# A change to a kernel

A Trainium2 kernel in raw Bass for eight cores. Each change is traced through the code before it is run; then its result is given, and at the end why.

## The inputs

From the reference program:

~~~python
D_MODEL = 1024
BATCH = 1
SEQ = 1024
DEPTH = 1
N_HEADS_A = 16
N_KV_A = 2
HEAD_DIM_A = 64
GROUP_A = N_HEADS_A // N_KV_A
CMP_BLOCK = 32
CMP_STRIDE = 16
CMP_HIDDEN = 128
SEL_BLOCK = 64
SEL_TOPK = 16
WINDOW = 512
Q_BLOCK = 128
N_HEADS_R = 4
KEY_DIM_R = 128
VAL_DIM_R = 256
RET_CHUNK = 128
D_FF = ((8 * D_MODEL + 767) // 768) * 256
ROPE_THETA = 10000.0
EPS = 1e-6
NEG = -1e30
BIG = 1e9
W_Q_A = N_HEADS_A * HEAD_DIM_A
W_KV_A = 3 * 2 * N_KV_A * HEAD_DIM_A
W_G_A = 3 * N_HEADS_A
W_Q_R = N_HEADS_R * KEY_DIM_R
W_K_R = N_HEADS_R * KEY_DIM_R
W_V_R = N_HEADS_R * VAL_DIM_R
W_G_R = N_HEADS_R * VAL_DIM_R
W_MERGE = 2 * D_MODEL
IN_WIDTHS = (W_Q_A, W_KV_A, W_G_A, W_Q_R, W_K_R, W_V_R, W_G_R, W_MERGE)
IN_SPLITS = tuple(int(v) for v in np.cumsum(IN_WIDTHS)[:-1])
N_IN = sum(IN_WIDTHS)
kernel_name = "nsa_retention_gated_hybrid_block"
_drawn_inputs = setup_inputs
def setup_inputs(seed: int = 0) -> dict:
    key = jax.random.key(seed)
    ks = jax.random.split(key, 20)
    f32 = jnp.float32
    L = DEPTH
    nrm = lambda k, shape, s: jax.random.normal(k, shape, f32) * s
    gain = lambda k: 1.0 + 0.1 * jax.random.normal(k, (L, D_MODEL), f32)
    cmp_in = CMP_BLOCK * HEAD_DIM_A
    return {
        "x": jax.random.normal(ks[0], (BATCH, SEQ, D_MODEL), f32),
        "g_pre_mix": gain(ks[1]),
        "w_in": nrm(ks[2], (L, D_MODEL, N_IN), D_MODEL ** -0.5),
        "cmp_pos_k": nrm(ks[3], (L, CMP_BLOCK, HEAD_DIM_A), 0.1),
        "cmp_w1_k": nrm(ks[4], (L, cmp_in, CMP_HIDDEN), cmp_in ** -0.5),
        "cmp_w2_k": nrm(ks[5], (L, CMP_HIDDEN, HEAD_DIM_A), CMP_HIDDEN ** -0.5),
        "cmp_pos_v": nrm(ks[6], (L, CMP_BLOCK, HEAD_DIM_A), 0.1),
        "cmp_w1_v": nrm(ks[7], (L, cmp_in, CMP_HIDDEN), cmp_in ** -0.5),
        "cmp_w2_v": nrm(ks[8], (L, CMP_HIDDEN, HEAD_DIM_A), CMP_HIDDEN ** -0.5),
        "w_branch_a": nrm(ks[9], (L, N_HEADS_A * HEAD_DIM_A, D_MODEL), (N_HEADS_A * HEAD_DIM_A) ** -0.5),
        "w_branch_b": nrm(ks[10], (L, N_HEADS_R * VAL_DIM_R, D_MODEL), (N_HEADS_R * VAL_DIM_R) ** -0.5),
        "w_out": nrm(ks[11], (L, D_MODEL, D_MODEL), D_MODEL ** -0.5),
        "g_post_mix": gain(ks[12]),
        "g_pre_ffn": gain(ks[13]),
        "w_ffn_gate": nrm(ks[14], (L, D_MODEL, D_FF), D_MODEL ** -0.5),
        "w_ffn_up": nrm(ks[15], (L, D_MODEL, D_FF), D_MODEL ** -0.5),
        "w_ffn_down": nrm(ks[16], (L, D_FF, D_MODEL), D_FF ** -0.5),
        "g_post_ffn": gain(ks[17]),
    }
def setup_inputs(seed=0):
    import zlib
    import numpy as np
    out = dict(_drawn_inputs(seed))
    spreads = {}
    factors = {'cmp_pos_k': 8.0}
    for name, (base, spread) in spreads.items():
        noise = np.random.default_rng([zlib.crc32(name.encode()), seed]).standard_normal(out[name].shape)
        drawn = base * np.exp(spread * noise) if base else spread * noise
        out[name] = __import__('jax').numpy.asarray(drawn.astype(out[name].dtype))
    for name, factor in factors.items():
        out[name] = (out[name] * factor).astype(out[name].dtype)
    return out
~~~

## The kernel

This version passes the check below. Parts that the changes do not touch are left out, as marked.

~~~python
from contextlib import ExitStack
import concourse.bass as bass
from concourse import mybir
F32 = mybir.dt.float32
FR = mybir.dt.float32r
ALU = mybir.AluOpType
ACT = mybir.ActivationFunctionType
AX = mybir.AxisListType
P = 128
CORES = 8
S = 1024
D = 1024
KC = D // P
CH = S // P
# ... lines 15 to 18 left out
DH = 64
# ... lines 20 to 26 left out
FCH = FF // 256
# ... lines 28 to 30 left out
BLOCK = 2048
B_KV, B_KR, B_KW, B_QA, B_GATE, B_QR, B_VR, B_FILL = 0, 2, 4, 5, 9, 10, 12, 16
FILLERS = ("gate",) * 2 + ("merge",) * 4 + ("b",) * 2
N_FILL, FIRST_B = len(FILLERS), FILLERS.index("b")
B_WA = B_FILL + 2 * N_FILL
B_WO, B_FFN = B_WA + 4, B_WA + 8
# ... lines 37 to 39 left out
NB = B_FFN + 3 * FCH
B_W1 = NB
ATT_SPLITS = range(B_FILL + 4, B_WA + 3)
POOL_SPLITS = [B_QA + 2, B_FILL + 1, B_FILL + 2, B_FILL + 3, *ATT_SPLITS, B_FFN + 2, *DOWN[:-3]]
WHOLE = (B_WO, B_WO + 1)
BLOCK_WIDTH = {b: KC * 48 if b == B_GATE else BLOCK for b in range(NB)}
DVE_HI = list(ATT_SPLITS)[1::2]
JOIN = {B_WO: 6, B_WO + 1: 7, B_WO + 2: 8}
SLOT, _round = list(range(6)), [0, 1, 2, 3]
for _b in range(6, NB):
    SLOT.append(JOIN[_b] if _b in JOIN else _round.pop(0))
    _round.append(SLOT[-1])
SLOT_USE = [SLOT[:b + 1].count(SLOT[b]) for b in range(NB)]
# ... lines 53 to 56 left out
C_ID = 48
C_MASK = C_ID + P
N_MASK = 2 * P + DH
C_W2K, C_W2V = C_MASK + N_MASK, C_MASK + N_MASK + P
# ... lines 61 to 63 left out
N_CONST = C_DEC + RH * P
def layer(nc, xt_d, x_d, w_d, const_d, rope_d, pad_d, gain_d, out_d):
    with ExitStack() as ctx:
        def sem(name):
            return ctx.enter_context(nc.semaphore(name))
        def tile(scope, name, shape, dt=F32):
            return scope.enter_context(nc.sbuf_tensor(name, [P, *shape], dt))
# ... lines 71 to 77 left out
        const = tile(ctx, "const_table", [N_CONST])
# ... lines 79 to 85 left out
        ident = const[:, C_ID:C_ID + P]
# ... lines 87 to 116 left out
        w1 = [tile(sc2a, f"cmp_w1_{c}", [BLOCK]) for c in "kv"]
# ... lines 118 to 121 left out
        kk = tile(sc2, "sel_k_hi_twice", [KV, S], FR)
        kkw = tile(sc2, "win_cmp_k_hi_twice", [KV, NWIN * P + DH], FR)
        klo = tile(sc2, "sel_k_lo_pad", [KV, S], FR)
        klw = tile(sc2, "win_cmp_k_lo_pad", [KV, NWIN * P + DH], FR)
        kch, kcl = kkw[:, :, NWIN * P:], klw[:, :, NWIN * P:]
        maskr = tile(sc2, "masks_r", [N_MASK], FR)
        identr = tile(sc2, "ident_r", [P], FR)
        gates = tile(sc2, "gates", [3 * HEADS])
        sc2b = ExitStack()
        kcs = tile(sc2b, "cmp_in_k", [KV, 16 * CPITCH])
        vcs = tile(sc2b, "cmp_in_v", [KV, 16 * CPITCH])
        qrow = tile(sc2b, "q_rows", [D])
        qt = tile(sc2b, "q_rope_part", [HALF])
        qrr = tile(sc2b, "ret_q_rows", [RH * P])
        GH = tile(sc2b, "ret_state_pre_hi", [KC, P], FR)
        GL = tile(sc2b, "ret_state_pre_lo", [KC, P], FR)
        vo = tile(sc2b, "ret_v_own", [2, DV])
        Rf = tile(sc2b, "ret_state", [2, DV])
        im = tile(sc2b, "ret_inner", [RH * P])
        qdT = tile(sc2b, "ret_q_T", [RH * P])
        kT = tile(sc2b, "ret_k_T", [RH * P])
        hb = tile(sc2b, "cmp_bias", [2])
        hid = tile(sc2b, "cmp_hidden", [2, KV * NCMP])
# ... lines 145 to 158 stand in the diff
        sco = ExitStack()
        vS = tile(sco, "sel_v_hi_lo", [CH, KV, P], FR)
        vW = tile(sco, "win_v_hi_lo", [NWIN, KV, P], FR)
        vC = tile(sco, "cmp_v_hi_lo", [KV, P], FR)
        sco.close()
        scb.close()
        scg = ExitStack()
        glog = tile(scg, "ret_gate", [D])
        scg.close()
        sc4 = ExitStack()
        turned = [(tile(sc4, f"rows_T_hi{i}", [KC, P], FR), tile(sc4, f"rows_T_lo{i}", [KC, P], FR)) for i in range(2)]
        slots += weight_slots(sc4, "late", 1)
        gain = tile(sc4, "gain_rows", [3, D])
        mixT = tile(sc4, "mix_T", [4, P])
        tile(sc4, "left_free", [256])
        tile(sc4, "gates_and_branches_in_place", [4 * D])
        slots += weight_slots(sc4, "last", 2)
# ... lines 176 to 192 left out
        w1_loaded = [sem("cmp_w1_k_loaded"), sem("cmp_w1_v_loaded")]
        block_hi, block_hi_dve = sem("block_hi"), sem("block_hi_dve")
        block_lo, block_lo_pool = sem("block_lo"), sem("block_lo_pool")
        multiplied = sem("blocks_multiplied")
# ... lines 197 to 207 left out
        def n_mult(b):
            return b - 4
        def load_sp(sp, b):
            before = earlier(b)
            if before is not None and before < 5:
                sp.wait_ge(*((kv_done, CH) if before < B_KR else (kr_done, CH)))
            elif before is not None:
                sp.wait_ge(multiplied, n_mult(before))
            if b == B_WO:
                sp.wait_ge(multiplied, n_mult(B_FILL + 2 * FIRST_B - 1))
            elif b in JOIN:
                sp.wait_ge(att_s, 2 * HEADS)
            sp.dma_start(raw_of(b), w_d[b, :, 0:BLOCK_WIDTH[b]]).then_inc(raw_loaded[SLOT[b]], 16)
        def split_act(act, b):
            act.wait_ge(raw_loaded[SLOT[b]], 16 * SLOT_USE[b])
            nc.scalar.activation(split_of(b)[0], raw_of(b), ACT.Copy).then_inc(block_hi, 1)
        def half_split_act(act, b, half):
# ... lines 225 to 227 left out
            done = nc.scalar.activation(split_of(b)[0][:, at], raw_of(b)[:, at], ACT.Copy)
# ... lines 229 to 233 left out
        def wait_hi(engine, b):
            if b in DVE_HI:
                engine.wait_ge(block_hi_dve, DVE_HI.index(b) + 1)
            else:
                engine.wait_ge(block_hi, sum(e not in DVE_HI and e not in WHOLE for e in range(b + 1)))
# ... lines 239 to 255 left out
        def split_dve(dve, b):
            wait_hi(dve, b)
            hi, lo = split_of(b)
            nc.vector.tensor_tensor(lo, raw_of(b), hi.bitcast(F32), ALU.subtract).then_inc(block_lo, 1)
# ... lines 260 to 263 left out
        def project_pe(pe, out, xh, xl, b, n, per, k0=0, k1=KC, wait=True, count=True):
            for k in range(k0, k1):
# ... lines 266 to 273 left out
                if count and r == per - 1:
                    mm.then_inc(multiplied, 1)
# ... lines 276 to 325 left out
        def x_hi_act(act, c, first=False):
# ... lines 327 to 332 left out
            nc.scalar.activation(x_of(c)[0][:, k], xt[:, c % 2, k], ACT.Copy).then_inc(x_hi, 1)
# ... lines 334 to 341 left out
        def keys_hi_act(act, c):
# ... lines 343 to 345 left out
            nc.scalar.activation(kph[:, c % 2, :], key_rows(c), ACT.Copy).then_inc(kp_hi, 1)
        def rows_hi_act(act, c):
            if c >= 1:
                act.wait_ge(g_done, KC * c)
            nc.scalar.activation(xsh[:], xr[:, c % 2, :], ACT.Copy).then_inc(xs_hi, 1)
        def stage1_act(act):
# ... lines 352 to 355 left out
            nc.scalar.activation(split_of(0)[0][:, 0:BLOCK // 2], raw_of(0)[:, 0:BLOCK // 2], ACT.Copy).then_inc(first_hi, 1)
            x_hi_act(act, 0)
            act.wait_ge(raw_loaded[0], 16)
            nc.scalar.activation(split_of(0)[0][:, BLOCK // 2:], raw_of(0)[:, BLOCK // 2:], ACT.Copy).then_inc(block_hi, 1)
            for b in (1, 2, 3):
                split_act(act, b)
# ... lines 362 to 364 left out
            for c in range(CH):
# ... lines 366 to 370 left out
                for dst, at in ((vs, 2 * P), (vcr, 3 * P), (rows, 0)):
                    w = 2 * P if dst is rows else P
                    done = nc.scalar.activation(dst[:, c, :], ps[:, c % 2, at:at + w], ACT.Copy, scale=rstd[:, c:c + 1])
# ... lines 374 to 382 left out
                for h in range(RH):
                    at = slice(h * P, (h + 1) * P)
                    nc.scalar.activation(key_rows(c)[:, at], ps[:, 3 + c % 2, at], ACT.Copy,
                                         scale=kscale[:, c, h:h + 1]).then_inc(kr_out, 1)
                if c >= WIN0:
                    act.wait_ge(kw_done, c - WIN0 + 1)
                    nc.scalar.activation(wrows[:, :, c - WIN0, :], ps[:, 2, 0:2 * P].rearrange("p (a n) -> p a n", a=2), ACT.Copy,
# ... lines 390 to 396 left out
                if c in (1, 3):
                    split_act(act, B_KW if c == 1 else B_QA)
# ... lines 399 to 407 left out
        def x_scale_dve(dve, c):
# ... lines 409 to 412 left out
            decay = const[:, C_DK + RH * c:C_DK + RH * (c + 1)]
# ... lines 414 to 419 left out
        def state_dve(dve, c):
            for f in range(KC):
                i = KC * c + f
                dve.wait_ge(g_done, i + 1)
                g = const[:, C_GT + f:C_GT + f + 1]
# ... lines 425 to 436 left out
        def stage1_dve(dve):
# ... lines 438 to 446 left out
            for b in (1, 2, 3):
                split_dve(dve, b)
# ... lines 449 to 451 left out
            for c in range(CH):
# ... lines 453 to 466 left out
                if c in (1, 3):
                    split_dve(dve, B_KW if c == 1 else B_QA)
# ... lines 469 to 485 left out
        def x_gain_pool(pool, c, first=False):
# ... lines 487 to 491 left out
            g = const[:, C_GT + k.start:C_GT + k.stop].unsqueeze(2).to_broadcast([P, k.stop - k.start, P])
# ... lines 493 to 513 left out
        def stage1_sp(sp):
            def x_turned(c, k, loaded):
                sp.dma_start(xt[:, c % 2, k], xt_d[c, :, k.start * P:k.stop * P].rearrange("p (k n) -> p k n", n=P)).then_inc(loaded, 16)
            def x_rows(c):
                sp.dma_start(xr[:, c % 2, :], x_d[c * P:(c + 1) * P, :]).then_inc(xr_loaded[c % 2], 16)
            sp.dma_start(const[:, 0:C_ID], const_d[:, 0:C_ID]).then_inc(gains_loaded, 16)
            x_turned(0, x_part(0, True), x_first_loaded)
            sp.dma_start(raw_of(0)[:, 0:BLOCK // 2], w_d[0, :, 0:BLOCK // 2]).then_inc(first_loaded, 16)
            x_turned(0, x_part(0, False), xt_loaded[0])
            sp.dma_start(raw_of(0)[:, BLOCK // 2:], w_d[0, :, BLOCK // 2:]).then_inc(raw_loaded[0], 16)
            for b in (1, 2, 3):
                load_sp(sp, b)
            x_turned(1, x_part(1, False), xt_loaded[1])
            x_rows(0)
            sp.dma_start(rope[:], rope_d).then_inc(rope_loaded, 16)
            x_rows(1)
            sp.dma_start(const[:, C_ID:], const_d[:, C_ID:]).then_inc(consts_loaded, 16)
            for c in range(2, CH):
                sp.wait_ge(x_lo, x_n(c - 2))
                x_turned(c, x_part(c, False), xt_loaded[c % 2])
                sp.wait_ge(xs_lo, c - 1)
                x_rows(c)
                if c == 2:
                    load_sp(sp, 4)
                    load_sp(sp, 5)
        qa_out, gate_out, qr_out = sem("q_out"), sem("gate_out"), sem("ret_q_out")
        q_roped, qr_roped = sem("q_roped"), sem("ret_q_roped")
        t_done, t_act, t_dve = sem("turned"), sem("turned_act"), sem("turned_dve")
        pads_set, c2_set = sem("pads_set"), sem("stage2_consts_set")
        gs_hi, gs_lo = sem("ret_pre_hi"), sem("ret_pre_lo")
        cmp_pos, cmp_hb, cmp_hid, cmp_kv, cmp_out, cmp_lo = (
            sem("cmp_positions"), sem("cmp_bias"), sem("cmp_hidden"), sem("cmp_kv"), sem("cmp_kv_out"), sem("cmp_k_lo"))
# ... lines 546 to 555 left out
        def turn_pe(pe, i, sources):
# ... lines 557 to 561 left out
            for j, src in enumerate(sources):
                mm = nc.tensor.transpose(ps[:, t_bank(i), j * P:(j + 1) * P], src, ident)
# ... lines 564 to 566 left out
        def values_pe(pe, h):
# ... lines 568 to 574 left out
            project_pe(pe, ps[:, vr_bank(h), 0:DV], XH, XL, B_VR + h, DV, 8, count=False)
        def state_values_pe(pe, h):
            pe.wait_ge(gs_lo, h + 1)
            project_pe(pe, ps[:, vr_bank(h), DV:2 * DV], GH, GL, B_VR + h, DV, 8, wait=False)
        def hidden_of(t):
            return ps[:, t, 0:KV * (NCMP + 2)].rearrange("p (v n) -> p v n", v=KV)
        def mlp_pe(pe, t):
            pe.wait_ge(qa_out, t + 1)
            pe.wait_ge(w1_loaded[t], 16)
# ... lines 584 to 586 left out
            src = (kcs, vcs)[t]
            for j in range(16):
                at = 2 * j % 16 * CPITCH + j // 8
                mm = nc.tensor.matmul(hidden_of(t), w1[t][:, j * P:(j + 1) * P], src[:, :, at:at + NCMP + 2],
# ... lines 591 to 610 left out
        Q_BANKS, CMP_BANK = (2, 0), 1
        def turn_q_pe(pe, g):
            pe.wait_ge(q_roped, g + 1)
            pe.wait_ge(*((gate_out, 1) if g == 0 else (cmp_hid, 1)))
            for j in range(4):
                mm = nc.tensor.transpose(ps[:, Q_BANKS[g], j * P:(j + 1) * P],
                                         qrow[:, (4 * g + j) * P:(4 * g + j + 1) * P], ident)
            mm.then_inc(tq_done, 1)
        def stage2_pe(pe):
# ... lines 620 to 623 left out
            for g in range(2):
                pe.wait_ge(kv_out, OWN + g)
                project_pe(pe, ps[:, g, :], XH, XL, B_QA + 2 * g, HALF, 4)
# ... lines 627 to 656 left out
            nc.tensor.matmul(ps[:, CMP_BANK, 0:KV * NCMP], const[:, C_W2K:C_W2K + P], hid[:, 0, :], start=True, stop=True)
            for v in range(KV):
                mm = nc.tensor.matmul(ps[0:NCMP, CMP_BANK, 256 + v * DH:256 + (v + 1) * DH],
                                      hid[:, 1, v * NCMP:(v + 1) * NCMP], const[:, C_W2V:C_W2V + DH], start=True, stop=True)
# ... lines 661 to 673 left out
        def turned_keys_act(act, i):
            hi, _, at, w = turned_keys(i)
            act.wait_ge(t_done, i + 1)
            for v in range(KV):
                half = slice(64 * v, 64 * v + 64)
                done = nc.scalar.activation(hi[half, v, at], ps[half, t_bank(i), 0:w], ACT.Copy)
# ... lines 680 to 694 left out
        def turned_cmp_act(act, i):
            act.wait_ge(t_done, i + 1)
            nc.scalar.activation(turned_cmp(i)[:, 0], by_offset(i, slice(0, 64)), ACT.Copy).then_inc(t_act, 1)
# ... lines 698 to 700 left out
        def state_split_act(act, h):
            if h >= 1:
                act.wait_ge(multiplied, n_mult(B_VR + h - 1))
            else:
                act.wait_ge(g_added, KC * OWN)
            nc.scalar.activation(GH[:], G[:, :, h * P:(h + 1) * P], ACT.Copy).then_inc(gs_hi, 1)
# ... lines 707 to 709 left out
        def value_out_act(act, h):
            act.wait_ge(multiplied, n_mult(B_VR + h))
            if h >= 2:
                act.wait_ge(o_done, h - 1)
            nc.scalar.activation(vo[:, h % 2, :], ps[:, vr_bank(h), 0:DV], ACT.Copy, scale=rs_own).then_inc(vo_out, 1)
# ... lines 715 to 717 left out
        def hidden_act(act, t):
            act.wait_ge(cmp_mlp, t + 1)
            nc.scalar.activation(hb[:, t:t + 1], hidden_of(t)[:, 0, NCMP + 1:NCMP + 2], ACT.Copy).then_inc(cmp_hb, 1)
# ... lines 721 to 723 left out
        def o_out_act(act, h):
            act.wait_ge(o_done, h + 1)
            nc.scalar.activation(ret[:, h, :], ps[:, O_BANKS[h], 0:DV], ACT.Copy).then_inc(o_out, 1)
        def stage2_act(act):
            for b in range(B_QA + 1, B_GATE + 1):
                split_act(act, b)
# ... lines 730 to 732 left out
            act.wait_ge(multiplied, n_mult(B_QA + 1))
            act.wait_ge(aq_scale, 1)
            nc.scalar.activation(qrow[:, 0:HALF], ps[:, 0, :], ACT.Copy, scale=aqscale[:]).then_inc(qa_out, 1)
            split_act(act, B_QR)
            act.wait_ge(multiplied, n_mult(B_QA + 3))
            nc.scalar.activation(qrow[:, HALF:D], ps[:, 1, :], ACT.Copy, scale=aqscale[:]).then_inc(qa_out, 1)
            split_act(act, B_QR + 1)
# ... lines 740 to 742 left out
            split_act(act, B_VR)
            act.wait_ge(multiplied, n_mult(B_GATE))
            nc.scalar.activation(gates[:], ps[:, 2, 0:48], ACT.Copy, scale=rs_own).then_inc(gate_out, 1)
            state_split_act(act, 0)
            act.wait_ge(multiplied, n_mult(B_QR + 1))
            act.wait_ge(q_scale, 1)
            for h in range(RH):
                at = slice(h * P, (h + 1) * P)
                nc.scalar.activation(qrr[:, at], ps[:, 3, at], ACT.Copy, scale=qscale[:, h:h + 1]).then_inc(qr_out, 1)
            split_act(act, B_VR + 1)
            turned_keys_act(act, T_KW0)
            turned_keys_act(act, T_KW1)
            act.wait_ge(t_done, T_K + 1)
            nc.scalar.activation(kT[:, 0:256], ps[:, t_bank(T_K), 0:256], ACT.Copy).then_inc(t_act, 1)
            value_out_act(act, 0)
            state_split_act(act, 1)
            split_act(act, B_VR + 2)
            value_out_act(act, 1)
            state_split_act(act, 2)
            hidden_act(act, 0)
            act.wait_ge(t_done, T_Q + 1)
            nc.scalar.activation(qdT[:, 0:256], ps[:, t_bank(T_Q), 0:256], ACT.Copy).then_inc(t_act, 1)
            turned_q_act(act, 0)
            split_act(act, B_VR + 3)
# ... lines 767 to 775 stand in the diff
            nc.scalar.activation(kch[:, :, 0:NCMP], ps[:, CMP_BANK, 0:KV * NCMP].rearrange("p (v n) -> p v n", v=KV), ACT.Copy)\
                .then_inc(cmp_out, 1)
            nc.scalar.activation(vC[0:NCMP, :, 0:DH], ps[0:NCMP, CMP_BANK, 256:256 + P].rearrange("p (v n) -> p v n", v=KV),
                                 ACT.Copy).then_inc(cmp_out, 1)
            o_out_act(act, 0)
            o_out_act(act, 1)
            split_act(act, B_FILL + 2)
            value_out_act(act, 3)
            exp_act(act, 0, 0)
            exp_act(act, 0, 1)
            o_out_act(act, 2)
            split_act(act, B_FILL + 3)
            exp_act(act, 1, 0)
            o_out_act(act, 3)
            exp_act(act, 1, 1)
        def turned_q_act(act, g):
# ... lines 792 to 802 stand in the diff
                src = ps[64 * a:64 * a + 64, Q_BANKS[g], :].rearrange("p (h n) -> p h n", h=4)
                done = nc.vector.tensor_tensor(q2[64:128, 8 * g + a:8 * g + 8:2, :], src,
                                               q2[0:64, 8 * g + a:8 * g + 8:2, :].bitcast(F32), ALU.subtract)
            done.then_inc(q_lo, 1)
        def stats_dve(dve, h):
            dve.wait_ge(o_out, h + 1)
            nc.vector.bn_stats(bst[:, h, :], ret[:, h, :]).then_inc(bn, 1)
        def stage2_dve(dve):
            split_dve(dve, B_QA + 1)
            split_dve(dve, B_QA + 3)
            split_dve(dve, B_GATE)
            turned_keys_dve(dve, T_KS0)
            turned_cmp_dve(dve, T_KC0)
            turned_cmp_dve(dve, T_VC0)
            for t, x in enumerate((kcs, vcs)):
                pos = const[:, C_POS + 16 * t:C_POS + 16 * (t + 1)].rearrange("p (n r) -> p r n", n=2)
                for v in range(KV):
                    spare = x[0:64, v, :].rearrange("p (r e n) -> p r e n", e=2, n=CPITCH)[:, :, :, NCMP + 1:]
                    for e in range(2):
                        done = nc.vector.tensor_copy(spare[:, :, e, :], pos[64 * e:64 * e + 64])
                done.then_inc(cmp_pos, 1)
            split_dve(dve, B_QR)
            split_dve(dve, B_QR + 1)
# ... lines 826 to 834 stand in the diff
            turned_keys_dve(dve, T_KW1)
            dve.wait_ge(t_act, T_K + 1)
            nc.vector.tensor_copy(kT[:, 256:512], ps[:, t_bank(T_K), 256:512]).then_inc(t_dve, 1)
            state_out_dve(dve, 0)
            state_split_dve(dve, 1)
            split_dve(dve, B_VR + 2)
            for t in (klo, klw):
                nc.vector.memset(t[64:128].bitcast(F32), 0.0).then_inc(pads_set, 1)
            state_out_dve(dve, 1)
            state_split_dve(dve, 2)
            dve.wait_ge(t_act, T_Q + 1)
            nc.vector.tensor_copy(qdT[:, 256:512], ps[:, t_bank(T_Q), 256:512]).then_inc(t_dve, 1)
            turned_q_dve(dve, 0)
# ... lines 848 to 869 stand in the diff
            nc.vector.reciprocal(gates[:], gates[:]).then_inc(g_inv, 1)
            dve.wait_ge(g_inv, 1)
            nc.vector.tensor_scalar(gates[:, 0:48:3], gates[:, 0:48:3], const[:, C_VALID:C_VALID + 1], None, ALU.mult)\
                .then_inc(g_ok, 1)
            dve.wait_ge(g_ok, 1)
            dve.wait_ge(cmp_out, 2)
            dve.wait_ge(pads_set, 3)
            nc.vector.tensor_tensor(kcl[0:64, :, 0:NCMP], ps[0:64, CMP_BANK, 0:KV * NCMP].rearrange("p (v n) -> p v n", v=KV),
# ... lines 878 to 884 stand in the diff
            weights_dve(dve, 0, 0)
            weights_dve(dve, 0, 1)
            max_dve(dve, 1, 0)
            max_dve(dve, 1, 1)
            weights_dve(dve, 1, 0)
            weights_dve(dve, 1, 1)
        def norm_stats_dve(dve):
            dve.wait_ge(bn, RH)
            for h in range(RH):
                nc.vector.bn_aggr(mv[:, h, :], bst[:, h, :]).then_inc(agg, 1)
            dve.wait_ge(agg, RH)
            nc.vector.tensor_scalar(lnv[:, 0, :], mv[:, :, 1], EPS, None, ALU.add).then_inc(ln_ve, 1)
        def norm_dve(dve, h):
            if h == 0:
                dve.wait_ge(ln_std, 1)
                nc.vector.reciprocal(lnv[:, 2, :], lnv[:, 1, :]).then_inc(ln_rs, 1)
                dve.wait_ge(ln_rs, 1)
            nc.vector.tensor_scalar(ret[:, h, :], ret[:, h, :], mv[:, h, 0:1], lnv[:, 2, h:h + 1],
                                    ALU.subtract, ALU.mult).then_inc(ret_ln, 1)
        def norm_pool(pool):
            pool.wait_ge(ret_ln, RH)
            pool.wait_ge(r_silu, 1)
            flat = ret[:].rearrange("p h e -> p (h e)")
            nc.gpsimd.tensor_tensor(flat, flat, glog[:], ALU.mult).then_inc(r_y, 1)
        def stage2_pool(pool):
            split_pool(pool, B_QA + 2)
            pool.wait_ge(qa_out, 1)
            rope_pool(pool, qrow[:, 0:HALF], qt[:], const[:, C_ROPEA:C_ROPEA + 96], 8, 32, q_roped)
            for t, (i, x) in enumerate(((T_KC1, kcs), (T_VC1, vcs))):
                pool.wait_ge(t_act, i + 1)
# ... lines 915 to 923 stand in the diff
            pool.wait_ge(qr_roped, 1)
            pool.wait_ge(qa_out, 2)
            rope_pool(pool, qrow[:, HALF:D], qt[:], const[:, C_ROPEA:C_ROPEA + 96], 8, 32, q_roped)
            pool.wait_ge(pads_set, 2)
            for v in range(KV):
                pool.dma_start(klo[64:65, v, :], pad_d).then_inc(pads_loaded, 16)
                pool.dma_start(klw[64:65, v, 0:NWIN * P], pad_d[:, WIN0 * P:S]).then_inc(pads_loaded, 16)
            pool.wait_ge(t_act, T_KW1 + 1)
            for v in range(KV):
                there, here = slice(64 * (1 - v), 64 * (1 - v) + 64), slice(64 * v, 64 * v + 64)
                for x in (kk, kkw):
                    w = S if x is kk else NWIN * P
                    pool.dma_start(x[there, v, 0:w], x[here, v, 0:w]).then_inc(keys_twice, 16)
            for n, (x, v) in enumerate(((vs[:], vS), (wrows[:, 1], vW))):
                x = x.rearrange("p c (v d) -> p c v d", v=KV)
                nc.gpsimd.tensor_copy(v[:, :, :, 0:DH], x).then_inc(v_hi, 1)
                pool.wait_ge(v_hi, n + 1)
                nc.gpsimd.tensor_tensor(v[:, :, :, DH:P], x, v[:, :, :, 0:DH].bitcast(F32), ALU.subtract).then_inc(v_lo, 1)
        tq_done, q_hi, q_lo, q_set = sem("q_turned"), sem("q_hi"), sem("q_lo"), sem("q_rows_set")
        att_s, att_nm, att_exp = sem("att_scores"), sem("att_neg_max"), sem("att_exp")
# ... lines 944 to 946 left out
        y_T, y_hi, att_y = sem("att_y_T"), sem("att_y_T_hi"), sem("att_y_T_lo")
# ... lines 948 to 966 left out
            taken_ = last_ % KC == 0 and s_ > 0 and (s_ == 1 or FILL_TO[-2] < last_ or
                                                     last_ // KC in (4, 5) and FILL_TO[-4] < last_)
            FILL_TO.append(last_ if taken_ or s_ == 0 else
                           min(round(KC + (FILL - KC) * (s_ + 1) / FILL_STEPS), (last_ // KC + 1) * KC, FILL))
        FILLED_AT = [-1] + [min(s_ for s_ in range(STEPS) if FILL_TO[s_] >= KC * (j + 1)) for j in range(1, N_FILL)]
        BLOCK_AT = [-1, -1] + [min(s_ for s_ in range(STEPS) if FILL_TO[s_] >= 4 * (i + 1)) for i in range(2, 2 * N_FILL)]
        SPLIT_AT = {b: BLOCK_AT[b - 4 - B_FILL] + 4 + (b == B_FILL + 5) for b in ATT_SPLITS}
        assert max(SPLIT_AT.values()) + 1 < STEPS
        NORM_AT, TURN_AT = FILLED_AT[1] + 1, (FILLED_AT[3] + 1, FILLED_AT[4] + 1)
        assert FILL_TO[-1] == FILL and TURN_AT[-1] < STEPS
        def scores_pe(pe, p, part):
            kv = p * KV // HEADS
            qa, qb = q2[:, p, :], q1[:, p % 4, :]
            def keys(out, k_hi, k_lo, masks):
                nc.tensor.matmul(out, qa, k_hi, start=True, stop=False)
                for col, w, m in masks:
                    nc.tensor.matmul(out[:, col:col + w], identr[:], m, start=False, stop=False)
# ... lines 984 to 990 stand in the diff
                keys(ps[:, 0, :], kk[:, kv, 0:HALF], klo[:, kv, 0:HALF], [])
                keys(ps[:, 1, :], kk[:, kv, HALF:S], klo[:, kv, HALF:S], [(3 * P, P, diag)]).then_inc(att_s, 1)
            else:
                keys(ps[:, 2, :], kkw[:, kv, 0:HALF], klw[:, kv, 0:HALF], [(0, P, edge)])
                keys(ps[:, 3, 0:P + DH], kkw[:, kv, HALF:], klw[:, kv, HALF:], [(0, P + DH, last)]).then_inc(att_s, 1)
        def probs_pe(pe, s):
            p, g = step(s)
            pe.wait_ge(*((att_exp, 3 * p + 1) if g < 2 else (att_p, p + 1)))
            if s >= 2:
                pe.wait_ge(pt_lo, s - 1)
            for j, (kind, kb) in enumerate(GROUPS[g]):
                w = DH if kind == "cmp" else P
                mm = nc.tensor.transpose(ps[0:w, T_BANK + s % 2, j * P:(j + 1) * P],
                                         (Ps if kind == "sel" else Pw)[:, p % 3, kb * P:kb * P + w], ident)
            if g == 3:
                mm = nc.tensor.transpose(ps[:, T_BANK + s % 2, 2 * P:3 * P], rg[:, p % 4, 1:2].to_broadcast([P, P]), ident)
            mm.then_inc(att_t, 1)
# ... lines 1008 to 1023 left out
        def fill_pe(pe, m0, m1):
            for m in range(m0, m1):
# ... lines 1026 to 1033 left out
                project_pe(pe, ps[:, F_BANK, :], hi, lo, B_FILL + 2 * j, HALF, 4, k, k + 1)
        def first_scores_pe(pe):
            pe.wait_ge(pads_loaded, 4 * 16)
            pe.wait_ge(keys_twice, 4 * 16)
            pe.wait_ge(c2_set, 6)
# ... lines 1039 to 1057 left out
        def probs_act(act, s):
# ... lines 1059 to 1063 left out
            if g == 3:
                if s >= 8:
                    act.wait_ge(y_sum, 2 * (s // 8) - 1)
                nc.scalar.activation(wsel[:, s % 2, :], ps[:, T_BANK + s % 2, 2 * P:3 * P], ACT.Copy).then_inc(w_sel, 1)
            nc.scalar.activation(pth[u % 2][:, s % 2, 0:w], ps[:, T_BANK + s % 2, 0:w], ACT.Copy).then_inc(pt_hi, 1)
# ... lines 1069 to 1076 left out
        def exp_act(act, p, part):
            def exp(kind, out, src):
                b = BR[kind]
                nc.scalar.activation(out, src, ACT.Exp, bias=nm[:, p % 2, b:b + 1],
# ... lines 1081 to 1086 left out
            if part == 0:
                exp("sel", Ps[:, p % 3, :], two_banks(0))
# ... lines 1089 to 1091 left out
        def fill_act(act, j):
            act.wait_ge(multiplied, n_mult(B_FILL + 2 * j + 1))
# ... lines 1094 to 1098 left out
            nc.scalar.activation(dst[:, at * HALF:(at + 1) * HALF], ps[:, F_BANK, :], ACT.Copy, scale=scale).then_inc(fill_out, 1)
        def pair_hi_act(act, pair):
            act.wait_ge(y_T, pair + 1)
            nc.scalar.activation(turned[1][0][:, pair, :], yT[:], ACT.Copy).then_inc(y_hi, 1)
        def pair_sum_dve(dve, pair):
# ... lines 1104 to 1110 left out
            for a in range(2):
                here, at = slice(64 * a, 64 * a + 64), slice(a * P, (a + 1) * P)
                for part, out in ((a, ya), (1 - a, yb)):
# ... lines 1114 to 1116 left out
        def pair_add(engine, ops, pair):
            engine.wait_ge(y_sum, 2 * pair + 2)
            if pair >= 1:
                engine.wait_ge(y_hi, pair)
                engine.wait_ge(att_y, pair)
            ops.tensor_tensor(yT[:], ya[:], yb[:], ALU.add).then_inc(y_T, 1)
        def pair_lo(engine, ops, pair):
            engine.wait_ge(y_hi, pair + 1)
            hi, lo = turned[1]
            ops.tensor_tensor(lo[:, pair, :], yT[:], hi[:, pair, :].bitcast(F32), ALU.subtract).then_inc(att_y, 1)
# ... lines 1127 to 1152 left out
        def max_dve(dve, p, part):
            i = p % 2
            dve.wait_ge(att_s, 2 * p + part + 1)
# ... lines 1156 to 1166 left out
            if p >= 4:
                dve.wait_ge(att_t, turned_by(p - 4, 1))
            for n, b in enumerate(branches):
                dve.wait_ge(att_c, 3 * p + 1 + part + n)
                nc.vector.tensor_scalar(rg[:, p % 4, b:b + 1], li[:, i, b:b + 1], 1e30, gates[:, 3 * p + b:3 * p + b + 1],
                                        ALU.min, ALU.mult).then_inc(att_w, 1)
        def weigh_pool(pool, p):
            pool.wait_ge(att_w, 3 * p + 3)
            for kind, at in (("win", slice(0, NWIN * P)), ("cmp", slice(NWIN * P, NWIN * P + DH))):
                x = Pw[:, p % 3, at]
                w = rg[:, p % 4, BR[kind]:BR[kind] + 1].to_broadcast([P, at.stop - at.start])
                done = nc.gpsimd.tensor_tensor(x, x, w, ALU.mult)
            done.then_inc(att_p, 1)
        def stage3_pool(pool):
            split_pool(pool, B_FILL + 1)
            for p in range(2):
                split_pool(pool, B_FILL + 2 + p)
# ... lines 1184 to 1190 stand in the diff
                    weigh_pool(pool, next_part(s - 1)[0])
                if s % 8 == 6 and s >= 8:
                    pair_lo(pool, nc.gpsimd, s // 8 - 1)
                if s == NORM_AT + RH:
                    norm_pool(pool)
                for b in SPLIT_AT:
                    if s in (SPLIT_AT[b], SPLIT_AT[b] + 1):
                        half_split_pool(pool, b, s - SPLIT_AT[b])
        def stage3_dve(dve):
            for s in range(STEPS):
                if s % 2 == 1 and s >= 3 and s - 2 + 8 <= STEPS:
                    weights_dve(dve, *next_part(s - 3))
                probs_dve(dve, s)
                if s % 2 == 0 and s + 8 < STEPS:
                    max_dve(dve, *next_part(s))
                for b in DVE_HI:
                    if s == SPLIT_AT[b] - 1:
# ... lines 1208 to 1232 left out
        def rows_pe(pe, i, src):
            if i >= 1:
                pe.wait_ge(tr_lo, i if i < 3 else i - 1)
            for j in range(4):
                mm = nc.tensor.transpose(ps[:, ROW_BANKS[i], j * P:(j + 1) * P],
                                         src[:, (4 * (i % 2) + j) * P:(4 * (i % 2) + j + 1) * P], ident)
# ... lines 1239 to 1248 left out
        def rows_act(act, i):
            hi, _, bank = turned_of(i)
            act.wait_ge(tr, i + 1)
            nc.scalar.activation(mixT[:] if i == 2 else hi, bank, ACT.Copy).then_inc(tr_hi, 1)
# ... lines 1253 to 1264 left out
        def mix_whole_pe(pe, b, bank):
# ... lines 1266 to 1270 left out
            mm.then_inc(multiplied, 1)
# ... lines 1272 to 1275 left out
        def ffn_down_pe(pe, j):
# ... lines 1277 to 1289 left out
            mm.then_inc(multiplied, 1)
        def ffn_turn_pe(pe, j):
# ... lines 1292 to 1294 left out
            for t in range(2):
                mm = nc.tensor.transpose(ps[:, hidden_bank(j), t * P:(t + 1) * P], hd[:, j % 2, t * P:(t + 1) * P], ident)
            mm.then_inc(f_t, 1)
        def stage4_pe(pe):
            def turn_rows(i, done, src):
                pe.wait_ge(done, i % 2 + 1)
                rows_pe(pe, i, src)
            pe.wait_ge(att_exp, 3 * HEADS)
            pv_pe(pe, PV_GROUPS - 1)
            rows_project_pe(pe, "att", B_WA, 4, 0)
            rows_project_pe(pe, "att", B_WA + 1, 5, 0)
            rows_project_pe(pe, "att", B_WA + 2, 4, 1)
            rows_project_pe(pe, "att", B_WA + 3, 5, 1, 0, 3)
            turn_rows(2, mixed, mix)
            rows_project_pe(pe, "att", B_WA + 3, 5, 1, 3, 4)
            mix_whole_pe(pe, B_WO, 6)
            turn_rows(3, mixed, mix)
            mix_whole_pe(pe, B_WO + 1, 7)
            rows_project_pe(pe, "mix", B_WO + 2, 6, 1)
            rows_project_pe(pe, "mix", B_WO + 3, 7, 1)
# ... lines 1315 to 1332 left out
        def sq_act(act, src, col, junk, done):
            nc.scalar.activation(junk, src, ACT.Square, accum_out=tot[:, col:col + 1]).then_inc(done, 1)
        def sqrt_ready_act(act):
            nc.scalar.activation(tot[:, 15:16], const[:, C_VALID:C_VALID + 1], ACT.Sqrt).then_inc(sqrt_ready, 1)
        def ffn_splits(j):
            def until(i):
                return min(GATE_UP[i][1] + 5, NB - 3) if i < FCH - 1 else NB - 2
            return range(until(j - 1) if j else B_FFN + 6, until(j))
        def stage4_act(act):
            def splits(blocks):
                for b in blocks:
                    split_act(act, b)
            pair_hi_act(act, HEADS // 2 - 1)
            splits(range(ATT_SPLITS.stop, B_WO))
            sqrt_ready_act(act)
            rows_act(act, 2)
            splits(range(B_WO + 2, B_FFN))
            rows_act(act, 3)
            splits(range(B_FFN, B_FFN + 2))
            for g in range(2):
                act.wait_ge(multiplied, n_mult(B_WO + 2 + g))
                sq_act(act, ps[:, 6 + g, :], g, junk4[:, g * HALF:(g + 1) * HALF], o_sq)
            root_act(act, 0, o_sq, o_ms, o_rms)
            split_act(act, B_FFN + 2)
# ... lines 1357 to 1364 left out
            split_act(act, B_FFN + 5)
            for j in range(FCH):
                splits(ffn_splits(j))
                act.wait_ge(multiplied, n_mult(GATE_UP[j][1]))
# ... lines 1369 to 1375 left out
            splits(range(NB - 2, NB))
# ... lines 1377 to 1379 left out
            for g in range(2):
                act.wait_ge(*((first_out, 1) if g == 0 else (multiplied, n_mult(DOWN[-1]))))
# ... lines 1382 to 1388 left out
        def hidden_hi_act(act, j):
            act.wait_ge(f_t, j + 1)
            if j >= 2:
                act.wait_ge(multiplied, n_mult(DOWN[j - 2]))
            nc.scalar.activation(hth[:, j % 2, :], ps[:, hidden_bank(j), 0:256], ACT.Copy).then_inc(f_hi, 1)
# ... lines 1394 to 1404 left out
        def stage4_dve(dve):
            def splits(blocks):
                for b in blocks:
                    if b not in POOL_SPLITS:
                        split_dve(dve, b)
            def half(g):
                return slice(g * HALF, (g + 1) * HALF)
            splits(range(ATT_SPLITS.stop, B_WO))
            dve.wait_ge(m_sig, 1)
            for g in range(2):
                dve.wait_ge(multiplied, n_mult(B_WA + 2 + g))
# ... lines 1416 to 1419 left out
            split_dve(dve, B_WO + 2)
            rows_dve(dve, 3)
            splits((B_WO + 3, B_FFN))
# ... lines 1423 to 1434 left out
            split_dve(dve, B_FFN + 1)
# ... lines 1436 to 1442 left out
            split_dve(dve, B_FFN + 3)
# ... lines 1444 to 1458 left out
            for j in (FCH - 2, FCH - 1):
                split_dve(dve, NB - FCH + j)
# ... lines 1461 to 1471 left out
                                               in1=x2[:, half(g)], op0=ALU.mult, op1=ALU.add).then_inc(e_y, 1)
        def stage4_pool(pool):
            pool.wait_ge(m_sig, 1)
            pool.wait_ge(pv_done, PV_GROUPS)
            nc.gpsimd.tensor_tensor(tb[:], ret[:].rearrange("p h e -> p (h e)"), mlog[:, D:2 * D], ALU.mult).then_inc(b_out, 1)
            pool.dma_start(gain[:, 1, :], gain_d[:, 1, :]).then_inc(late_loaded, 16)
            pool.dma_start(xown[:], x_d[OWN * P:S, :]).then_inc(late_loaded, 16)
            pool.dma_start(gain[:, 0, :], gain_d[:, 0, :]).then_inc(mid_loaded, 16)
            pool.wait_ge(late_loaded, 32)
            nc.gpsimd.tensor_tensor(xg[:], xown[:], gain[:, 1, :], ALU.mult).then_inc(x_gained, 1)
            pool.wait_ge(x_gained, 1)
            pool.wait_ge(mid_loaded, 16)
            nc.gpsimd.tensor_tensor(gain[:, 1, :], gain[:, 1, :], gain[:, 0, :], ALU.mult).then_inc(x_gained, 1)
            pool.dma_start(gain[:, 2, :], gain_d[:, 2, :]).then_inc(end_loaded, 16)
            for b in POOL_SPLITS:
                if b > B_WO:
                    split_pool(pool, b)
# ... lines 1489 to 1495 stand in the diff
                sp.dma_start(out_d[:, g * HALF:(g + 1) * HALF], y[:, g * HALF:(g + 1) * HALF]).then_inc(stored, 16)
            sp.wait_ge(stored, 32)
        @block.gpsimd
        def _(pool):
            stage1_pool(pool)
            stage2_pool(pool)
            stage3_pool(pool)
            stage4_pool(pool)
        @block.tensor
        def _(pe):
            stage1_pe(pe)
            stage2_pe(pe)
            stage3_pe(pe)
            stage4_pe(pe)
        @block.scalar
        def _(act):
            stage1_act(act)
# ... lines 1513 to 1521 left out
def kernel(**inputs):
# ... lines 1523 to 1561 left out
    assert len(blocks) == NB + 2
# ... lines 1563 to 1572 left out
    const = np.zeros((P, N_CONST), np.float32)
    const[:, C_GT:C_GT + KC] = a["g_pre_mix"][0].reshape(KC, P).T
    j_tok = np.arange(S).reshape(CH, P)
    dk = np.exp(log_g[None, None, :] * (OWN * P - 1.0 - j_tok)[:, :, None])
    dk[OWN] = 1.0
    const[:, C_DK:C_DK + RH * CH] = dk.transpose(1, 0, 2).reshape(P, -1)
    const[:, C_DQ:C_DQ + RH] = np.exp(log_g[None, :] * (i[:, None] + 1.0)) * P ** -0.5
    const[:, C_ID:C_ID + P] = np.eye(P)
    const[:, C_MASK:C_MASK + P] = np.where(i[None, :] > i[:, None], neg, 0)
    const[:, C_MASK + P:C_MASK + 2 * P] = np.where(i[None, :] <= i[:, None], neg, 0)
    const[:, C_W2K:C_W2K + P] = np.concatenate([a["cmp_w2_k"][0]] * 2, 1)
    const[:, C_W2V:C_W2V + DH] = a["cmp_w2_v"][0]
    const[:, C_POS:C_POS + 32] = np.concatenate([a[f"cmp_pos_{c}"][0].reshape(16, P).T for c in "kv"], 1)
    dec = np.where(i[None, None, :] >= i[None, :, None], np.exp(-log_g[:, None, None] * (i[None, :, None] + 1.0)), 0.0)
    const[:, C_DEC:C_DEC + RH * P] = dec.transpose(1, 0, 2).reshape(P, -1)
    maps = []
    for core in range(CORES):
        first = (OWN - core) * P
        xl = np.zeros((S, D), np.float32)
        xl[first:] = x[:S - first]
        pos = np.maximum(np.arange(S) - first, 0)
# ... lines 1594 to 1596 left out
        c = const.copy()
        c[:, C_MASK + 2 * P:C_MASK + N_MASK] = np.where(seen, 0, neg)
# ... lines 1599 to 1602 left out
        maps.append({
# ... lines 1604 to 1608 left out
            "pad": np.where(np.arange(S) < first, neg, np.float32(0)).reshape(1, S).astype(np.float32),
# ... lines 1610 to 1616 left out
    return np.concatenate([r.results[c]["out"] for c in range(CORES)], 0).reshape(1, S, D)
~~~

## The check

Each version is built for the chip and then run in the instruction-level simulator with its race detector on. The run must end, and the outputs must be finite and agree with the reference within bounds. A version can fail by a data race, a semaphore race, a deadlock, NaN or inf, wrong values, a read of memory that it has not written, or a refusal by the build. The simulator fills memory that was never written with NaN and refuses most reads of bytes that still belong to an earlier tile.

## Change 1, to the kernel above

~~~diff
--- before.py
+++ after.py
@@ -145,14 +145,14 @@
         sc2b.close()
         sc3 = ExitStack()
         q2 = tile(sc3, "q_hi_lo", [HEADS, P], FR)
+        Ps = tile(sc3, "probs_sel", [3, S])
+        ya, yb, yT = (tile(sc3, n, [P]) for n in ("att_y_near", "att_y_far", "att_y_T"))
         q1 = tile(sc3, "q_hi_one", [4, P], FR)
         Pw = tile(sc3, "probs_win_cmp", [3, NWIN * P + DH])
-        Ps = tile(sc3, "probs_sel", [3, S])
         pth.append(tile(sc3, "probs_T_hi_odd", [2, HALF], FR))
         ptl = [tile(sc3, f"probs_T_lo_{i}", [2, HALF], FR) for i in ("even", "odd")]
         nm, ls, li = (tile(sc3, n, [2, 3]) for n in ("neg_max", "row_sum", "row_sum_inv"))
         rg = tile(sc3, "row_weight", [4, 3])
-        ya, yb, yT = (tile(sc3, n, [P]) for n in ("att_y_near", "att_y_far", "att_y_T"))
         sc3.close()
         sc2.close()
         scv.close()
@@ -767,9 +767,9 @@
             turned_q_act(act, 1)
             value_out_act(act, 2)
             state_split_act(act, 3)
+            split_act(act, B_FILL)
             hidden_act(act, 1)
             nc.scalar.activation(gates[:], gates[:], ACT.Exp, scale=-1.0).then_inc(g_exp, 1)
-            split_act(act, B_FILL)
             split_act(act, B_FILL + 1)
             act.wait_ge(cmp_kv, 1)
             act.wait_ge(c2_set, 6)
@@ -792,11 +792,13 @@
             act.wait_ge(tq_done, g + 1)
             for a in range(2):
                 src = ps[64 * a:64 * a + 64, Q_BANKS[g], :].rearrange("p (h n) -> p h n", h=4)
+                if g == 0:
+                    act.wait_ge(q_roped, 2)
+                    nc.scalar.activation(q1[0:64, a:4:2, :], src[:, 0:2, :], ACT.Copy).then_inc(q_set, 2)
                 nc.scalar.activation(q2[0:64, 8 * g + a:8 * g + 8:2, :], src, ACT.Copy).then_inc(q_hi, 1)
-        def query(engine, ops, p):
-            if p >= 4:
-                engine.wait_ge(att_s, 2 * (p - 4) + 2)
-            ops.tensor_copy(q1[0:64, p % 4, :], q2[0:64, p, :].bitcast(F32)).then_inc(q_set, 1)
+        def query_pool(pool, p):
+            pool.wait_ge(att_s, 2 * (p - 4) + 2)
+            nc.gpsimd.tensor_copy(q1[0:64, p % 4, :], q2[0:64, p, :].bitcast(F32)).then_inc(q_set, 1)
         def turned_q_dve(dve, g):
             dve.wait_ge(q_hi, 2 * g + 2)
             for a in range(2):
@@ -826,9 +828,13 @@
             turned_keys_dve(dve, T_KS1)
             dve.wait_ge(kr_roped, CH)
             nc.vector.tensor_scalar(qscale[:], const[:, C_DQ:C_DQ + RH], rs_own, None, ALU.mult).then_inc(q_scale, 1)
-            split_dve(dve, B_VR)
             turned_cmp_dve(dve, T_KC1)
             turned_cmp_dve(dve, T_VC1)
+            split_dve(dve, B_VR)
+            nc.vector.tensor_copy(maskr[:, 0:P], const[:, C_MASK + P:C_MASK + 2 * P]).then_inc(c2_set, 1)
+            nc.vector.tensor_copy(maskr[:, P:2 * P], const[:, C_MASK:C_MASK + P]).then_inc(c2_set, 1)
+            nc.vector.tensor_copy(maskr[:, 2 * P:], const[:, C_MASK + 2 * P:C_MASK + N_MASK]).then_inc(c2_set, 1)
+            nc.vector.tensor_copy(identr[:], ident).then_inc(c2_set, 1)
             state_split_dve(dve, 0)
             split_dve(dve, B_VR + 1)
             turned_keys_dve(dve, T_KW0)
@@ -848,22 +854,17 @@
             dve.wait_ge(in_done, 1)
             nc.vector.tensor_tensor(im[:], ps[:, INNER_BANK, :], const[:, C_DEC:C_DEC + RH * P], ALU.mult).then_inc(im_out, 1)
             split_dve(dve, B_VR + 3)
-            nc.vector.tensor_copy(maskr[:, 0:P], const[:, C_MASK + P:C_MASK + 2 * P]).then_inc(c2_set, 1)
-            nc.vector.tensor_copy(maskr[:, P:2 * P], const[:, C_MASK:C_MASK + P]).then_inc(c2_set, 1)
-            nc.vector.tensor_copy(maskr[:, 2 * P:], const[:, C_MASK + 2 * P:C_MASK + N_MASK]).then_inc(c2_set, 1)
-            nc.vector.tensor_copy(identr[:], ident).then_inc(c2_set, 1)
             nc.vector.memset(vC[0:64].bitcast(F32), 0.0).then_inc(c2_set, 1)
             nc.vector.memset(kch.bitcast(F32), 0.0).then_inc(c2_set, 1)
             nc.vector.memset(kcl[0:64].bitcast(F32), 0.0).then_inc(pads_set, 1)
             turned_q_dve(dve, 1)
             state_out_dve(dve, 2)
             state_split_dve(dve, 3)
+            split_dve(dve, B_FILL)
             dve.wait_ge(cmp_mlp, 2)
             nc.vector.memset(q1[64:128].bitcast(F32), 0.0).then_inc(q_zero, 1)
             dve.wait_ge(q_zero, 1)
             nc.vector.memset(q1[64:65].bitcast(F32), 1.0).then_inc(q_one, 1)
-            for p in range(4):
-                query(dve, nc.vector, p)
             dve.wait_ge(g_exp, 1)
             nc.vector.tensor_scalar(gates[:], gates[:], 1.0, None, ALU.add).then_inc(g_one, 1)
             dve.wait_ge(g_one, 1)
@@ -878,7 +879,6 @@
                                     kch[0:64, :, 0:NCMP].bitcast(F32), ALU.subtract).then_inc(cmp_lo, 1)
             nc.vector.tensor_tensor(vC[0:NCMP, :, DH:P], ps[0:NCMP, CMP_BANK, 256:256 + P].rearrange("p (v n) -> p v n", v=KV),
                                     vC[0:NCMP, :, 0:DH].bitcast(F32), ALU.subtract).then_inc(cmp_lo, 1)
-            split_dve(dve, B_FILL)
             state_out_dve(dve, 3)
             max_dve(dve, 0, 0)
             max_dve(dve, 0, 1)
@@ -915,9 +915,6 @@
                 pool.wait_ge(t_dve, i + 1)
                 pool.wait_ge(cmp_pos, t + 1)
                 pool.dma_start(x[64:128, :, 0:15 * CPITCH], x[0:64, :, CPITCH:16 * CPITCH]).then_inc(cmp_up[t], 16)
-            pool.wait_ge(multiplied, n_mult(B_QA))
-            for t in range(2):
-                pool.dma_start(w1[t][:], w_d[B_W1 + t]).then_inc(w1_loaded[t], 16)
             pool.wait_ge(q_roped, 1)
             pool.wait_ge(qr_out, RH)
             rope_pool(pool, qrr[:], qt[:], const[:, C_ROPER:C_ROPER + 192], RH, 64, qr_roped)
@@ -984,7 +981,7 @@
                 return nc.tensor.matmul(out, qb, k_lo, start=False, stop=True)
             edge, diag, last = maskr[:, 0:P], maskr[:, P:2 * P], maskr[:, P:N_MASK]
             if part == 0:
-                pe.wait_ge(q_set, p + 1)
+                pe.wait_ge(q_set, max(p + 1, 4))
             if p >= 1:
                 pe.wait_ge(att_exp, 3 * p - 2 if part == 0 else 3 * p)
             if part == 0:
@@ -1184,7 +1181,7 @@
                 weigh_pool(pool, p)
             for s in range(STEPS):
                 if s % 4 == 1 and s // 4 + 4 < HEADS:
-                    query(pool, nc.gpsimd, s // 4 + 4)
+                    query_pool(pool, s // 4 + 4)
                 if s % 8 == 3 and s >= 8:
                     pair_add(pool, nc.gpsimd, s // 8 - 1)
                 if s % 4 == 3 and s + 6 < STEPS:
@@ -1489,7 +1486,13 @@
         @block.sync
         def _(sp):
             stage1_sp(sp)
-            for b in (*range(6, B_WA), B_WO, *range(B_WA, B_WA + 3), B_WO + 1, B_WO + 2, B_WA + 3, *range(B_WO + 3, NB)):
+            for b in range(6, B_FILL):
+                if b in (13, 15):
+                    sp.wait_ge(multiplied, n_mult(B_QA))
+                    t = (b - 13) // 2
+                    sp.dma_start(w1[t][:], w_d[B_W1 + t]).then_inc(w1_loaded[t], 16)
+                load_sp(sp, b)
+            for b in (*range(B_FILL, B_WA), B_WO, *range(B_WA, B_WA + 3), B_WO + 1, B_WO + 2, B_WA + 3, *range(B_WO + 3, NB)):
                 load_sp(sp, b)
             for g in range(2):
                 sp.wait_ge(e_y, g + 1)
~~~

### Trace

1. The diff, hunk by hunk.
- Allocation in `sc3`: `Ps` and `ya, yb, yT` move to directly behind `q2`. `q1`, `Pw`, `pth` odd, `ptl`, `nm/ls/li` and `rg` get other addresses.
- ACT stage 2: `split_act(act, B_FILL)` moves before `hidden_act(act, 1)`.
- `turned_q_act`: for g == 0, ACT waits `q_roped` 2 and writes `q1[0:64]` from PSUM, `q_set` += 2 per half. `query` becomes `query_pool`.
- DVE: `split_dve(B_VR)` moves behind the two `turned_cmp_dve`. Four `c2_set` copies (`maskr`, `identr`) move up. `split_dve(B_FILL)` moves up. The four `query(dve, ...)` calls go.
- Pool: the `w1` loads and their wait go; SP issues them before blocks 13 and 15.
- PE: `q_set` wait becomes `max(p + 1, 4)`.

2. Addresses. `sc2b` and `sc3` start at one base, since `sc2b.close()` precedes `sc3`. The `n=2` spare columns from `NCMP + 1` give CPITCH = NCMP + 3, so 66 with 63 compressed blocks. In bytes, `sc2b` is: `kcs` 0–8448, `vcs` –16896, `qrow` –20992, `qt` –23040, `qrr` –25088, `GH` –29184, `GL` –33280, `vo` –35328, `Rf` –37376, `im` –39424, `qdT` –41472, `kT` –43520, then `hb`, `hid` to about 44560.
New `sc3` (NWIN 5): `q2` 0–8192, `Ps` –20480, `ya/yb/yT` –22016, `q1` –24064, `Pw` –32512, `pth` odd –36608, `ptl` –44800, then the small tiles. The sum of sizes is unchanged, so no space question arises.

3. Does the early ACT write of `q1` (22016–24064) hit live `qt` or `qrr`? Pool uses `qt` in three ropes: query half 0, `qrr`, query half 1, the last signalling `q_roped` 2. `act.wait_ge(q_roped, 2)` therefore covers every use of `qt` and the rope of `qrr`. PE then reads `qrr` for the turn T_Q. ACT runs `act.wait_ge(t_done, T_Q + 1)` before `turned_q_act(act, 0)`, so those transposes are complete. No reader remains in the printed lines.

4. Does that wait close a cycle? Pool reaches the third rope through `qr_roped` 1 and `qa_out` 2; ACT supplies `qr_out` and both `qa_out` much earlier. Pool's `pads_set` wait stands after the rope. There is no cycle.

5. Are the values in `q1` right? For a = 0 the slice `0:4:2` is heads 0, 2, and `src[:, 0:2]` is the first two pairs; `q2` gets heads 0, 2, 4, 6 from the same `src`. For a = 1 it is 1, 3. Both are ACT Copy into FR, so `q1` equals `q2` hi for p = 0..3. Shapes are [64, 2, 128] on both sides. ScalarE may read PSUM, as the neighbouring `q2` write also does.

6. Count of `q_set`: ACT gives 2 + 2 = 4, Pool 12 more. PE waits 4 for p = 0..3, 5 for p = 4, 16 for p = 15. Can Pool's increment stand in for ACT's? `query_pool(4)` waits `att_s` 2, which PE signals only after `q_set` 4 has passed. The thresholds are unambiguous, and each row of `q1` is overwritten only after its scores.

7. `q_set` came from DVE behind the memsets of `q1[64:128]`; now it does not cover them. Who orders PE after the row of ones? DVE signals `q_one`, and no printed line waits for it. `first_scores_pe` shows `pads_loaded`, `keys_twice`, `c2_set` 6, then lines 1039 to 1057 are left out. `c2_set` 6 comes before the memsets on DVE, so it does not cover them. A semaphore of its own suggests a wait there, but this rests on unseen lines and stays the main doubt.

8. Are those memsets safe at the new address? They write partitions 64:128 over `qt` and `qrr`. DVE has passed `q_hi` 2 in `turned_q_dve(dve, 0)`, which ACT raises only after `q_roped` 2 and `t_done` T_Q + 1. Ordered.

9. `Ps` over `kcs` tail, `vcs` and `qrow`: first write is `exp_act(act, 0, 0)`. ACT earlier waits `cmp_mlp` 2 in `hidden_act(act, 1)` and `tq_done` 2 in `turned_q_act(act, 1)`. The readers are finished.

10. `Pw` over `qrr`, `GH`, `GL`: the last reader is `state_values_pe(3)`. `values_pe` projects with `count=False`, so `multiplied` for B_VR + 3 is raised by the state projection, and `value_out_act(act, 3)` waits for it before `exp_act`. `pth` odd over `GL`, `vo`, `Rf` follows `o_out_act(act, 3)` on ACT. `ptl` over the tail of `Rf`, `im`, `qdT`, `kT`, `hb`, `hid` is written by DVE after the high parts from ACT; `hid` was consumed at `cmp_kv`. `nm` lies past `hid`. These hold.

11. Later tiles over `sc3`: blocks in JOIN load after `att_s` 2·HEADS, while `Ps` is still being read. Does a "last" raw buffer now fall on `ya`, or on `Ps` where `q1` used to lie? The base of `sc4` and `weight_slots` are left out, so the address cannot be formed. It remains open.

12. SP and `w1`. Slots rotate over 0–3, so load 12 (slot 2) waits `multiplied` 4 for block 8, and the wait of 1 before block 13 is already met. `w1[1]` follows load 14, which waits 6 for block 10. `mlp_pe` feeds `hidden_act(0)`, placed after `value_out_act(act, 1)`, so neither load waits on the MLP. What `sc2a` overlays is left out; the dropped order behind Pool's `t_act` and `t_dve` waits could matter only there. The explicit guard is kept.

13. The DVE moves. `turned_cmp_dve` of T_KC1 and T_VC1 needs PE's turns, for which ACT waits too in turns that can only stand before `split_act(act, B_VR)`, since no printed ACT line after it does them. Thus PE cannot need B_VR before them. `split_dve(B_FILL)` waits for ACT's split, now issued before `hidden_act(1)`; load 16 waits `multiplied` 8, while ACT has already seen B_VR + 2. The orders of `block_hi` and `block_lo` are unchanged. The early `maskr` and `identr` copies, with the two later memsets of `vC` and `kch`, still total `c2_set` 6; `gates` and `kcs` just behind them are also written in early stage 2.

14. Weighing. Nothing printed fails. The riskiest new access is the ACT write of `q1` over `qt` and `qrr`, closed by `act.wait_ge(q_roped, 2)` with the earlier T_Q wait. The residue is a data race through the `q_one` wait, the JOIN slots or the `w1` overlay, all in lines left out. The forecast is a pass.

Verdict before the run: it passes the check (chance of passing: 70 in 100).

### Result

The version passed the check. It also gave the right result on a Trainium2 chip.

## Why change 1 passed

A near version failed with a data race:

~~~text
RaceCondition: Single-core race (core 0)
WRITE(q_hi_one) without proper synchronization with prior op READ(cmp_in_v) that updates cmp_in_v_lower to 16, but this WRITE only waited on cmp_in_v_lower >= 0. The prior op is SDMA packets on SWDGE queue 0 (qPoolDynamic) engines 0,1,2,3,4,5,6,7,8,9,10,11,12,13,14,15 (#1 on engine 0).
Prior Instruction I-439 :  PL DMACopy wait:S[cmp_positions]>=2 out=[dt.float32@cmp_in_v_set+135168:[[2112, 64], [1056, 2], [1, 990]]] in=[dt.float32@cmp_in_v_set+66:[[2112, 64], [1056, 2], [1, 990]]] queue=qPoolDynamic mode=Copy oob_is_err=True cce_op=AluOpType.bypass single_packet=False ant_dge_precooked=False  update:S[cmp_in_v_lower]+=16
[cut]
~~~

From that version to this one:

~~~diff
--- before.py
+++ after.py
@@ -146,12 +146,12 @@
         sc3 = ExitStack()
         q2 = tile(sc3, "q_hi_lo", [HEADS, P], FR)
+        Ps = tile(sc3, "probs_sel", [3, S])
+        ya, yb, yT = (tile(sc3, n, [P]) for n in ("att_y_near", "att_y_far", "att_y_T"))
         q1 = tile(sc3, "q_hi_one", [4, P], FR)
         Pw = tile(sc3, "probs_win_cmp", [3, NWIN * P + DH])
-        Ps = tile(sc3, "probs_sel", [3, S])
         pth.append(tile(sc3, "probs_T_hi_odd", [2, HALF], FR))
         ptl = [tile(sc3, f"probs_T_lo_{i}", [2, HALF], FR) for i in ("even", "odd")]
         nm, ls, li = (tile(sc3, n, [2, 3]) for n in ("neg_max", "row_sum", "row_sum_inv"))
         rg = tile(sc3, "row_weight", [4, 3])
-        ya, yb, yT = (tile(sc3, n, [P]) for n in ("att_y_near", "att_y_far", "att_y_T"))
         sc3.close()
         sc2.close()
@@ -793,7 +793,8 @@
             for a in range(2):
                 src = ps[64 * a:64 * a + 64, Q_BANKS[g], :].rearrange("p (h n) -> p h n", h=4)
+                if g == 0:
+                    act.wait_ge(q_roped, 2)
+                    nc.scalar.activation(q1[0:64, a:4:2, :], src[:, 0:2, :], ACT.Copy).then_inc(q_set, 2)
                 nc.scalar.activation(q2[0:64, 8 * g + a:8 * g + 8:2, :], src, ACT.Copy).then_inc(q_hi, 1)
-                if g == 0:
-                    nc.scalar.activation(q1[0:64, a:4:2, :], src[:, 0:2, :], ACT.Copy).then_inc(q_set, 2)
         def query_pool(pool, p):
             pool.wait_ge(att_s, 2 * (p - 4) + 2)
~~~

The easiest place to break is the new ACT write of `q1[0:64]` in `turned_q_act(act, 0)`, placed before `hidden_act(act, 1)`.

In the near version `q1` lay directly behind `q2`, at bytes 8192 to 10240 of the shared base. `vcs` occupies 8448 to 16896. The message names this pair: WRITE of `q_hi_one` against the Pool DMA's READ of `cmp_in_v`, and it says that the write had waited on `cmp_in_v_lower` only for 0, so for none of the 16 counts that the DMA adds. ACT had waited for the key half (`hidden_act(act, 0)`), not the value half. In the older passing kernel DVE wrote `q1` behind `dve.wait_ge(cmp_mlp, 2)`.

Now `Ps` takes the bytes over `vcs`, and its first write, `exp_act(act, 0, 0)`, comes after `hidden_act(act, 1)` has waited for `cmp_mlp` 2. `q1` sits at 22016 to 24064, over `qt` and `qrr`. `act.wait_ge(q_roped, 2)` covers the last rope, and the earlier wait on `t_done` covers the turned `qrr`, likely its last reader.

Each new copy also precedes the `q_hi` increment of its half, and `turned_q_dve(dve, 0)` waits for both increments. Its reads of PSUM bank 2 therefore follow all reads by `turned_q_act(act, 0)`; the Trainium skill's page "PSUM — Partial Sum Buffer" forbids two engines in one bank and quadrant at the same time. The near order left that open (likely; the message does not name it).

The deciding rule, a compute write to a reused address needs a wait or an explicit drain that covers the last accesses to those bytes by other engines and by DMAs, comes from the message and the code.

The trace in hindsight. One step is partly false. Step 11 says that the blocks in `JOIN` load after `att_s` 2·HEADS, but `B_WO` is in `JOIN` and `load_sp` takes the branch `if b == B_WO:` for it, which waits for `multiplied` and not for `att_s`. The question that step 11 leaves open, what the late slots overlay, therefore covers an earlier load as well. Steps 2, 3 and 9 decided it: recounted, `q1` is 22016 to 24064 and `Ps` 8192 to 20480, and the message's stride of 1056 (16 times 66) and count of 990 (15 times 66) confirm a pitch of 66. No step looked at ACT's extra read of bank 2 beside `turned_q_dve`, which the copy's place before `q_hi` keeps safe. Steps 7, 11 and 12 rested on left-out lines (`q_one`, the late slots, the `w1` overlay), and step 13 on an inference about ACT's unprinted turns. The pass settles all of these for the simulator, and the chip gave the right result in the run reported.

To carry over. When a compute write to a tile in reused SBUF moves to an earlier point or another engine, recompute which earlier tiles share its bytes and find the wait or explicit drain that covers each one's last reads and writes; for an added PSUM read, check that the increment releasing another engine to that bank comes after it.
